# A change to a kernel

A Trainium2 kernel in raw Bass. Each change is traced through the code before it is run; then its result is given, and at the end why.

## The inputs

From the reference program:

~~~python
D_MODEL = 1024
BATCH = 1
SEQ = 512
DEPTH = 1
CHUNK = 64
MEM_LEN = 256
Q_BLOCK = 128
EPS = 1e-6
RET_HEADS = 4
RET_DK = D_MODEL // RET_HEADS
RET_DV = 2 * RET_DK
RET_THETA_BASE = 10000.0
DIFF_HEADS = 8
DIFF_DK = D_MODEL // (2 * DIFF_HEADS)
DIFF_DV = 2 * DIFF_DK
ROPE_THETA = 500000.0
ROT_DIM = DIFF_DK // 4
LAMBDA_INIT_SCALE = 0.1
MEM_HEADS = 4
MEM_DH = D_MODEL // MEM_HEADS
D_FF = 2816
N_BRANCHES = 3
RET_QK_W = RET_HEADS * RET_DK
RET_V_W = RET_HEADS * RET_DV
DIFF_QK_W = DIFF_HEADS * 2 * DIFF_DK
DIFF_V_W = DIFF_HEADS * DIFF_DV
MEM_Q_W = MEM_HEADS * MEM_DH
GATE_W = N_BRANCHES * D_MODEL
IN_SPLITS = (RET_QK_W, RET_QK_W, RET_V_W, RET_V_W, DIFF_QK_W, DIFF_QK_W, DIFF_V_W, MEM_Q_W, GATE_W)
D_IN = int(sum(IN_SPLITS))
IN_OFFSETS = tuple(int(o) for o in np.cumsum(IN_SPLITS)[:-1])
DEPTH_2 = 2
A_HEADS = 4
A_DK = 128
A_DV = 128
CONV_K = 4
B_HEADS = 4
B_DK = 128
B_DV = 128
C_HEADS = 16
C_KV_HEADS = 4
C_GROUP = C_HEADS // C_KV_HEADS
C_HD = 64
def setup_inputs(seed=0):
    out = dict(first_inputs(seed))
    for name, value in second_inputs(seed + 1).items():
        if name != "x":
            out[name + "_2"] = value
    return out
def setup_inputs(seed=0):
    import zlib
    import numpy as np
    out = dict(_drawn_inputs(seed))
    spreads = {}
    factors = {'b_gate': 8.0,
     'mem_norm': 8.0,
     'mem_q_norm': 8.0,
     'mem_k_norm': 8.0,
     'i_bias_b_2': 200.0,
     'diff_q_norm': 7.387,
     'diff_k_norm': 8.0,
     'diff_lambda_q1': 6.206,
     'diff_lambda_k1': 8.0,
     'diff_lambda_q2': 6.114,
     'diff_lambda_k2': 8.0,
     'diff_subln': 6.778,
     'ffn2_norm': 7.231,
     'sinks_c_2': 2.765}
    for name, (base, spread) in spreads.items():
        noise = np.random.default_rng([zlib.crc32(name.encode()), seed]).standard_normal(out[name].shape)
        drawn = base * np.exp(spread * noise) if base else spread * noise
        out[name] = __import__('jax').numpy.asarray(drawn.astype(out[name].dtype))
    for name, factor in factors.items():
        out[name] = (out[name] * factor).astype(out[name].dtype)
    return out
~~~

## The kernel

This version passes the check below. Parts that the changes do not touch are left out, as marked.

~~~python
from contextlib import ExitStack
import math
import numpy as np
import concourse.bass as bass
from concourse import mybir
F32 = mybir.dt.float32
F32R = mybir.dt.float32r
I32 = mybir.dt.int32
ALU = mybir.AluOpType
ACT = mybir.ActivationFunctionType
AX = mybir.AxisListType.X
T = 512
D = 1024
EPS = 1e-6
PT = 4
RR = 4
RS = 6
NTMP = 7
AHEAD = 1
NSLOT = 20
NSM = 640
LAM_INIT = 0.8 - 0.6 * math.exp(-0.3 * 0)
C_ID, C_ONE, C_TRI, C_MD, C_BAND, C_B2, C_INV, C_LV = 0, 128, 256, 384, 512, 768, 770, 776
C_I64 = C_LV + 6 * 64
NCST = C_I64 + 64
# ... lines 26 to 61 left out
def _cols(a, n):
    return np.ascontiguousarray(np.asarray(a).reshape(n, 128).T)
def _rep(a, n):
    return np.broadcast_to(np.asarray(a).reshape(1, n), (128, n))
QORDER = [(8 * p + j, 8 * p + 4 + j) for p in range(2) for j in range(4)]
DPAIR = [i + 8 if i < 8 else i - 8 if i < 16 else i for i in range(32)]
SPAIR = [i ^ 16 for i in range(32)]
def head_cols(c0):
    return [(c0 + d, 1, 16) for d in (0, 32, 16, 48)]
def in_pairs(a):
    return np.concatenate([a[c:c + n] for c, _, n in head_cols(0)])
LAMS = ("diff_lambda_q1", "diff_lambda_k1", "diff_lambda_q2", "diff_lambda_k2")
def _bq(i):
    b = np.asarray(i["b_qkv_c_2"]).reshape(-1)
    out = np.zeros((128, 10), np.float32)
    for t, (a, c) in enumerate(QORDER):
        out[0:64, t] = in_pairs(b[64 * a:64 * a + 64])
        out[64:128, t] = in_pairs(b[64 * c:64 * c + 64])
    for t in (8, 9):
        for half in (0, 64):
            out[half:half + 64, t] = in_pairs(b[128 * t + half:128 * t + half + 64])
    return out
VEC = [
# ... lines 85 to 89 left out
    ("dq", 1, lambda i: np.tile(np.asarray(i["diff_q_norm"]).reshape(64, 1), (2, 1))),
    ("dk", 1, lambda i: np.tile(np.asarray(i["diff_k_norm"]).reshape(64, 1), (2, 1))),
    ("dqp", 1, lambda i: np.tile(np.asarray(i["diff_q_norm"]).reshape(64, 1)[DPAIR + list(range(32, 64))], (2, 1))),
    ("dkp", 1, lambda i: np.tile(np.asarray(i["diff_k_norm"]).reshape(64, 1)[DPAIR + list(range(32, 64))], (2, 1))),
# ... lines 94 to 112 left out
VOFF = {}
NVEC = 0
# ... lines 115 to 117 left out
KNOWN = {}
class Marks:
    def __init__(self, ctx, nc, known):
        self.ctx, self.nc, self.known = ctx, nc, known
        self.sems, self.count, self.value, self.step = {}, {}, {}, 0
    def sem(self, part):
        if part not in self.sems:
            self.sems[part] = self.ctx.enter_context(self.nc.semaphore(part))
        return self.sems[part]
    def up(self, engine, name, *i, by=1):
        part = engine + "_" + name.partition("_")[0]
        self.count[part] = self.count.get(part, 0) + by
        assert (name, *i) not in self.value, (name, *i)
        self.value[name, *i] = part, self.count[part], self.step
        return self.sem(part), by
    def at(self, name, *i):
        if not self.known:
            return self.sem("any"), 1
        part, count, _ = self.known[name, *i]
        return self.sem(part), count
    def step_of(self, name, *i):
        return self.known[name, *i][2] if self.known else 0
WARM = 14
WHOLE = ("n1", "nmix", "nff", "nfin", "na", "nr", "nf0", "nc1", "nf1")
GROUPS = [[0, 1]] + [list(range(g, g + 4)) for g in range(2, 22, 4)]
WG, WU, WD = ("ffn1_w_gate", "ffn2_w_gate"), ("ffn1_w_up", "ffn2_w_up"), ("ffn1_w_down", "ffn2_w_down")
O_RQ, O_RK, O_RV, O_RG, O_DQ, O_DK, O_DV, O_MQ, O_G = 0, 1024, 2048, 4096, 6144, 7168, 8192, 9216, 10240
BOFF = 2056
MQS = (0, 1, 4, 2, 3, 5, 6, 7)
SLOT = [dict(q=0, k=1, v=2, T=3, qd=4, L=5, at=6, U=7, X=8), dict(q=9, k=10, v=11, T=12, qd=13, L=14, at=15, U=16, X=17),
# ... lines 148 to 187 left out
        before = f[:2] if f[0][0] == "r_out" else f[:1]
# ... lines 189 to 221 left out
def plan_ab():
# ... lines 223 to 228 left out
    def pair(a, b, fills, xs):
# ... lines 230 to 244 left out
        return out
    def ml(h, first=True):
        return ([("m_q", h), ("m_k", h), ("m_og", h)] if first else []) + [
            ("m_w", h), ("m_sc", h, 0), ("m_sc", h, 1), ("m_sc", h, 2), ("m_sc", h, 3), ("m_nd", h), ("m_f", h), ("m_fin", h)]
# ... lines 249 to 254 left out
    fa.sort(key=lambda t: t[0])
# ... lines 256 to 261 left out
def plan_mixout(n, w):
    return [("to", n, m) for m in range(8)]
# ... lines 264 to 296 left out
def plan():
    p = plan_ffn(0) + plan_ret() + plan_diff() + plan_mem() + plan_ffn(1) + plan_ab()
    p += [("o_open", "w_out_ab_2", k) for k in (0, 1, 2, 4, 5, 6, 7, 3)] + [("ple", 0, 0)] + [("to", "nab", m) for m in range(8)]
    p += plan_feed(0, "nab", "nf0", "ns0")
    p += plan_swa() + [("ple", 1, 0)] + [("to", "nco", m) for m in range(8)]
    return p + plan_feed(1, "nco", "nf1", "ns1")
# ... lines 303 to 332 left out
STEPS = split(plan())
def between(a, b):
    return STEPS[STEPS.index(a):STEPS.index(b)] if b else STEPS[STEPS.index(a):]
ORDER = [
# ... lines 337 to 440 left out
PLAN = (between(STEPS[0], ("d_v", 0))
# ... lines 442 to 455 left out
LATE = {
# ... lines 457 to 490 left out
def turns(engine):
    place = {s: n + LATE[engine][s] + math.copysign(0.5, LATE[engine][s]) if s in LATE[engine] else n for n, s in enumerate(PLAN)}
    return sorted((p, min(n, math.floor(p)), s) for n, (s, p) in enumerate(place.items()))
MUL, ADD, SUB, MAX, MIN, POW = ALU.mult, ALU.add, ALU.subtract, ALU.max, ALU.min, ALU.pow
TWO_PI_HI, TWO_PI_MID = 6.28125, float(np.float32(0.0019350051879882812))
TURN = (TWO_PI_HI, TWO_PI_MID, float(2 * math.pi - TWO_PI_HI - TWO_PI_MID))
PI_LO = float(np.float32(3.1415925))
MAGIC = 12582912.0
def program(nc, x_in, mem_in, p_in, pos1, pos2, lam_in, vec_in, cst_in, dm_in, wst, out, total, dry=False):
    blocks = []
    with ExitStack() as ctx:
        sb = lambda n, s, d=F32: ctx.enter_context(nc.sbuf_tensor(n, s, d))
        PS = ctx.enter_context(nc.psum_tensor("PS", [128, 8, 512], F32))
        X = sb("X", [128, 8, T])
        HH, HL = sb("HH", [128, 8, T], F32R), sb("HL", [128, 8, T], F32R)
        AH, AL = sb("AH", [128, 8, T], F32R), sb("AL", [128, 8, T], F32R)
        ACC = sb("ACC", [128, 8, T])
        AR = sb("AR", [128, NSLOT, T])
        RAW = sb("RAW", [128, RR, PT * 128])
        WH, WL = sb("WH", [128, RS, PT * 128], F32R), sb("WL", [128, RS, PT * 128], F32R)
        CST = sb("CST", [128, NCST])
        TAB = sb("TAB", [128, 4, T])
        VC = sb("VC", [128, NVEC])
        TMP = sb("TMP", [128, NTMP, T])
        SM = sb("SM", [128, NSM])
        LAM = sb("LAM", [128, 8])
        RBT = sb("RBT", [128, T + 256])
        RB, RBM = RBT[:, 0:T], RBT[:, T:T + 256]
        SC = sb("SC", [128, 16, 16])
        SR = sb("SR", [128, 4, 16])
        Z = sb("Z", [128, 6, 32])
        marks = Marks(ctx, nc, {} if dry else KNOWN)
        at = marks.at
# ... lines 524 to 526 left out
        vcol = lambda k, i=0: VC[:, VOFF[k] + i:VOFF[k] + i + 1]
        one1, neghalf, b2 = vcol("one"), vcol("neghalf"), CST[:, C_B2:C_B2 + 2]
        lam, nlam = LAM[:, :], LAM[:, 5:6]
        quarter = lambda ap, i: ap[:, 128 * i:128 * i + 128]
# ... lines 531 to 533 left out
        DM = AR[:, 16:20, :].rearrange("p a t -> p (a t)")
# ... lines 535 to 544 left out
        lv_t = lambda h: half(slot(h, "T"), 0)
        p_sum = lambda h: ar((18, 19, 5, 14)[h])
        convs = [tuple(s[1:]) for s in PLAN if s[0] == "c"]
        conv_before = dict(zip(convs[2:], convs))
        conv_out = lambda h, j: tmp(1 - convs.index((h, j)) % 2)
        place = {}
        def small(stage, key, n):
            if (stage, key) not in place:
                place[stage, key] = place.get(stage, 0)
                place[stage] = place[stage, key] + n
                assert place[stage] <= NSM, (stage, key)
            a = place[stage, key]
            return SM[:, a:a + n]
        NORM = {"n1": ("a", 1 / D, 8, 4, 1, 1.0), "nmix": ("b", 1 / D, 8, 4, 1, 1.0), "nmem": ("c", 1 / D, 8, 2, 1, 1.0),
                "nff": ("d", 1 / D, 8, 4, 1, 1.0), "nfin": ("e", 1 / D, 8, 4, 1, 1.0), "na": ("e", 1 / D, 8, 4, 1, 1.0)}
        for n_ in ("nab", "nf0", "ns0", "nc1", "nco", "nf1", "ns1"):
            NORM[n_] = ("f" if n_ in ("nab", "nf0", "ns0", "nc1") else "h", 1 / D, 8, 4, 1, 1.0)
        for h_ in range(4):
            NORM["nr", h_] = ("b", 1 / 512, 4, 4, 1, 1.0)
            NORM["nq", h_] = NORM["nk", h_] = ("e", 1.0, 1, 4, 1, 1.0)
            NORM["no", h_] = ("e", 1 / 128, 1, 4, 1, 1.0)
            NORM["nml", h_] = ("e", 1 / 128, 1, 4, 1, 1.0)
        for h_ in range(8):
            NORM["nd", h_] = ("b", 1 / 64, 2, 4, 4, 1.0)
            NORM["nt", h_] = ("b", 1 / 128, 1, 4, 1, 1.0 - LAM_INIT)
        NORM["nqm"] = ("c", 1 / 256, 4, 4, 4, 1.0)
        NORM["nkm"] = ("c", 1 / 256, 4, 2, 4, 1.0)
        def last(n):
            return NORM[n][2] - (1 if (n if isinstance(n, str) else n[0]) in WHOLE else 2)
        def nw(n):
            st, _, _, nt, ncol, _ = NORM[n]
            key = n if isinstance(n, str) else (n[0], n[1] % 2)
            return small(st, key, 3 * nt * ncol).rearrange("p (a c) -> p a c", a=3)
        def nwt(n, a):
            return nw(n)[:, a, :].rearrange("p (t c) -> p t c", t=NORM[n][3])
        def nr(n):
            return nwt(n, 1)
        mem_gain = small("c", "mem_gain", 2)
        eps_mix = small("b", "eps_mix", 16).rearrange("p (t c) -> p t c", c=4)
        def d_stats(h):
            return small("b", ("d_st", h % 2), 32).rearrange("p (t c) -> p t c", t=4)
        def nsum(n):
            key = ("sum", n[0], n[1] % 2)
            return small(NORM[n][0], key, NORM[n][3] * NORM[n][4]).rearrange("p (t c) -> p t c", t=NORM[n][3])
        def nq_eps(h):
            return small("e", ("nq_eps", h), 4).rearrange("p (t c) -> p t c", c=1)
        def grown(n, k):
            return {"nab": ("square", "nf0", k), "nco": ("square", "nf1", k), "ns0": ("gate_kept", 0, k), "ns1": ("gate_kept", 1, k)}[n]
        def behind(k):
            return ([k - 1] if k else []) + ([7] if k == 7 else [])
        def added(l, m):
            return ("x_ple", 1, m) if l else ("lo", "nc1", m)
        def sq(n, k):
            if n == "n1":
                return ar(k)
            s, a, b = {"na": (0, 1, 2), "nmem": (6, 0, 1), "nf0": (0, 1, 2), "nf1": (0, 1, 2), "nc1": (0, 1, 2)}.get(n, (6, 4, 5))
            return tmp(s if k == 0 else (a, b)[(k - 1) % 2])
        bank_of, last_out, given, turn, lent = {}, [None] * 8, [0] * 8, [0], {}
        started = []
        def lend(label):
            i = min(range(8), key=lambda b: (marks.step_of(*last_out[b]) if last_out[b] else -1, given[b]))
            turn[0] += 1
            given[i] = turn[0]
            before, last_out[i], bank_of[label] = last_out[i], label, i
            return [before] if before else []
        def psum(*label):
            return PS[:, bank_of[label], :]
        def tensor(e):
            def up(name, *i):
                return marks.up("pe", name, *i)
            def bank(*label):
                for mark in lend(label):
                    e.wait_ge(*at(*mark))
                return PS[:, bank_of[label], :]
            def block(name, l, rows, cols):
                i = len(blocks)
                p, c = i // PT, (i % PT) * 128
                blocks.append((name, l, rows, cols))
                if i % PT == 0:
                    e.wait_ge(*at("panel_hi", p))
                return i, WH[:, p % RS, c:c + 128], WL[:, p % RS, c:c + 128]
            def mm(o, l, r, a, z):
                return e.matmul(o, l, r, start=a, stop=z, skip_group_check=True)
            def mm3(o, w, xh, xl, a, z, need_lo=None):
                i, h, lo = w
                first = mm(o, h, xh, a, False)
                if i % PT == 0 and i:
                    first.then_inc(*up("panel_used", i // PT - 1))
                if need_lo:
                    e.wait_ge(*at(*need_lo))
                mm(o, h, xl, False, False)
                if i % PT == 0:
                    e.wait_ge(*at("panel_lo", i // PT))
                return mm(o, lo, xh, False, z)
            def lin(done, label, name, l, cols, ks, opd="H", need=None, n=T, rows=0, rowlist=None):
                o = bank(*label)[:, 0:n]
                hh, ll = (HH, HL) if opd == "H" else (AH, AL)
                for j, k in enumerate(ks):
                    w = block(name, l, rowlist[j] if rowlist else [(rows + 128 * j, 1, 128)], cols)
                    hi, lo = need(k) if need else (None, None)
                    if hi:
                        e.wait_ge(*at(*hi))
                    z = mm3(o, w, hh[:, k, 0:n], ll[:, k, 0:n], j == 0, j == len(ks) - 1, lo)
                z.then_inc(*up("mm", *done))
            def row_of(outs, k, first, last, tiles, opd, need=None, done=None, rowlist=None):
                hh, ll = (HH, HL) if opd == "H" else (AH, AL)
                for j, (o, (name, l, cols)) in enumerate(zip(outs, tiles)):
                    w = block(name, l, rowlist[k] if rowlist else [(128 * k, 1, 128)], cols)
                    hi, lo = need if need and j == 0 else (None, None)
                    if hi:
                        e.wait_ge(*at(*hi))
                    z = mm3(o, w, hh[:, k, :], ll[:, k, :], first, last, lo)
                if done:
                    z.then_inc(*up("mm", *done))
            def tok_row(outs, k, name, l, col, ncol, opd, first, last, done=None):
                hh, ll = (HH, HL) if opd == "H" else (AH, AL)
                ws = [block(name, l, [(128 * k, 1, 128)], [(col + 128 * j, 1, 128)]) for j in range(ncol // 128)]
# ... lines 662 to 665 left out
                if i % PT == 0:
                    e.wait_ge(*at("panel_lo", p))
                for t, o in enumerate(outs):
                    xh, xl = hh[:, k, 128 * t:128 * t + 128], ll[:, k, 128 * t:128 * t + 128]
                    a = mm(o[:, 0:ncol], xh, wh, first, False)
                    if t == 0 and i % PT == 0 and i:
                        a.then_inc(*up("panel_used", p - 1))
                    mm(o[:, 0:ncol], xh, wl, False, False)
                    z = mm(o[:, 0:ncol], xl, wh, False, last)
                if done:
                    z.then_inc(*up("mm", *done))
            def columns(o, col, q, ind, first, nt=4):
                for t in range(nt):
                    z = mm(o[:, 64 * t + col:64 * t + col + ind.shape[1]], quarter(q, t), ind, first and t == 0, True)
                return z
            def across(o, q):
                for t in range(4):
                    z = e.transpose(quarter(o, t), quarter(q, t), ident)
                return z
            def turned(label, done, src, n=4):
                o = bank(*label)
                for t in range(n):
                    z = e.transpose(quarter(o, t), src(t), ident)
                z.then_inc(*up("mm", *done))
            def spread(n, label, done, col=0):
                e.wait_ge(*at("factor", n))
                r = nr(n)
                turned(label, done, lambda t: r[:, t, col:col + 1].to_broadcast([128, 128]), NORM[n][3])
            cc = lambda c0, n=128: [(c0, 1, n)]
            opened = {}
            sel = lambda h: CST[0:4, C_ID + h:C_ID + h + 1].to_broadcast([4, 128])
            e.wait_ge(*at("warm"))
            for _ in range(WARM):
                z = mm(PS[:, 7, 0:128], quarter(ar(19), 0), quarter(ar(19), 0), True, True)
            z.then_inc(*up("mm", "warm"))
            for marks.step, (kind, *i) in enumerate(PLAN):
                started.append(-(-len(blocks) // PT))
                if kind == "fac":
                    n = i[0]
                    K = NORM[n][2]
                    o = bank("var", n)
                    e.wait_ge(*at("gathered_fin" if n in ("nfin", "n1") else "gathered", n, last(n)))
                    z = columns(o, 0, sq(n, 0), one1, True, NORM[n][3])
                    if last(n) < K - 1:
                        e.wait_ge(*at("square", n, K - 1))
                        z = columns(o, 0, sq(n, K - 1), one1, False, NORM[n][3])
                    z.then_inc(*up("mm", "fac", n))
                elif kind == "bc":
                    spread(i[0], ("rb", i[0]), ("bc", i[0]))
                elif kind == "f_open":
                    f, k = i
                    n = ("n1", "nff")[f]
                    if k == 0:
                        opened[kind] = [bank(w, f, m) for m in (0, 1) for w in ("gate", "up")]
                    tiles = [(w[f], 0, cc(128 * m)) for m in (0, 1) for w in (WG, WU)]
                    row_of(opened[kind], k, k == 0, k == 7, tiles, "H", (("hi", n, k), ("lo", n, k)), ("f_open", f) if k == 7 else None)
                elif kind == "f_extra":
                    lin(("gate", i[0], 2), ("gate", i[0], 2), WG[i[0]], 0, cc(256), range(8))
                elif kind == "f_up":
                    f, gi, j, m = i
                    if m > 1:
                        if m > 2:
                            lin(("gate", f, m), ("gate", f, m), WG[f], 0, cc(128 * m), range(8))
                        lin(("up", f, m), ("up", f, m), WU[f], 0, cc(128 * m), range(8))
                elif kind == "f_down":
                    f, gi, m = i
                    g = GROUPS[gi]
                    lin(("down", f, gi, m), ("x_ffn", f, gi, m), WD[f], 0, cc(128 * m), [4 * (gi % 2) + j for j in range(len(g))], "A",
                        (lambda k: (("act_hi", f, g[k % 4]), ("act_lo", f, g[k % 4]))) if m == 0 else None, rows=128 * g[0])
                elif kind == "r_open":
                    k = i[0]
                    if k == 0:
                        opened[kind] = [bank("r_even", 0, 0), bank("r_odd", 0, 0), bank("r_even", 0, 1)]
                    tiles = [("w_in", 0, [(O_RQ, 2, 128)]), ("w_in", 0, [(O_RQ + 1, 2, 128)]), ("w_in", 0, [(O_RK, 2, 128)])]
                    row_of(opened[kind], k, k == 0, k == 7, tiles, "H", (("hi", "nmix", k), ("lo", "nmix", k)), ("r_lin", 0, 2) if k == 7 else None)
                elif kind == "r_lin":
                    h, j = i
                    lin(("r_lin", h, j), (("r_even", "r_odd")[j % 2], h, j // 2), "w_in", 0,
                        [((O_RQ, O_RK)[j // 2] + 256 * h + j % 2, 2, 128)], range(8))
                elif kind == "r_v":
                    h, k = i
                    if k == 0:
                        opened[kind] = [bank("r_v", h, t) for t in range(4)]
                    tok_row(opened[kind], k, "w_in", 0, O_RV + 512 * h, 512, "H", k == 0, k == 7, ("r_v", h) if k == 7 else None)
                elif kind == "r_sc":
                    h, j = i
                    n = 512 - 128 * j
                    o = bank("r_sc", h, j)[:, 0:n]
                    if j == 0:
                        e.wait_ge(*at("rotated", h, 1))
                    mm(o, quarter(ar(2), j), ar(0)[:, 128 * j:512], True, False)
                    mm(o, quarter(ar(3), j), ar(1)[:, 128 * j:512], False, True).then_inc(*up("mm", "r_sc", h, j))
                elif kind == "r_pv":
                    h, m = i
# ... lines 760 to 770 left out
                elif kind == "r_fac":
                    n = ("nr", i[0])
                    o = bank("var", n)
                    e.wait_ge(*at("gathered", n, last(n)))
                    across(o, sq(n, 0)).then_inc(*up("mm", "fac", n))
                elif kind == "r_fin":
                    spread(("nr", i[0]), ("r_normed", i[0], 3), ("r_fin", i[0]))
                elif kind == "r_out":
                    h, m = i
# ... lines 780 to 790 left out
                elif kind == "d_f":
                    h = i[0]
                    o = bank("d_wide", h)
                    e.wait_ge(*at("d_square", h, 0))
                    across(o, tmp(4)).then_inc(*up("mm", "d_across", h))
                    o = bank("d_added", h, 1)
                    e.wait_ge(*at("d_square", h, 1))
                    across(o, tmp(5)).then_inc(*up("mm", "fac", ("nd", h)))
                elif kind == "d_vt":
                    h = i[0]
# ... lines 801 to 806 left out
                elif kind == "d_sc":
                    h, q = i
                    nk = 128 * (q + 1)
                    for r in range(2):
# ... lines 811 to 814 left out
                        mm(o[:, 0:nk], ar(2 * (h % 2))[lo:lo + 64, 128 * q:128 * q + 128], ar(2 * (h % 2) + 1)[lo:lo + 64, 0:nk],
                           True, True).then_inc(*up("mm", "d_sc", h, q, r))
                elif kind == "d_turn":
                    h, q = i
# ... lines 819 to 828 left out
                elif kind == "d_t1":
                    n = ("nt", i[0])
                    o = bank("var", n)
                    e.wait_ge(*at("do_square", i[0]))
                    across(o, tmp(1)).then_inc(*up("mm", "fac", n))
                elif kind == "d_t2":
                    spread(("nt", i[0]), ("do_normed", i[0]), ("d_t2", i[0]))
                elif kind == "mq":
                    m = i[0]
                    lin(("mq", m), ("mq", m), "w_in", 0, cc(O_MQ + 128 * m), range(8))
                    if m > 1 and m % 2 == 0:
# ... lines 840 to 842 left out
                        e.wait_ge(*at("mq_pair", p))
                        columns(opened["nqm"], p, tmp(2 + 2 * (p % 2)), one1, p == 0).then_inc(*up("mm", "mq_sum", p))
                elif kind == "nqm":
                    e.wait_ge(*at("mq_pair", 3))
                    columns(opened["nqm"], 3, tmp(4), one1, False).then_inc(*up("mm", "mq_sum", 3))
                elif kind == "mg":
                    br, m = i
# ... lines 850 to 855 left out
                elif kind == "mkl":
# ... lines 857 to 859 left out
                    if m and m % 2 == 0:
# ... lines 861 to 863 left out
                        e.wait_ge(*at("mk_pair", p))
                        columns(opened["nkm"], p, tmp(2 + 2 * (p % 2)), one1, p == 0, 2).then_inc(*up("mm", "mk_sum", p))
                elif kind == "nkm":
                    e.wait_ge(*at("mk_pair", 3))
                    columns(opened["nkm"], 3, tmp(4), one1, False, 2).then_inc(*up("mm", "mk_sum", 3))
                elif kind == "mkn":
                    spread("nkm", ("mk_normed", i[0], 1), ("mkn", i[0]), i[0])
# ... lines 871 to 917 left out
                elif kind == "gs":
                    o = bank("gs_exp", 2)
                    e.wait_ge(*at("g_logs"))
                    mm(o[:, 0:16], tri, SC[:, 1, :], True, True)
                    mm(o[:, 16:32], ones, SC[:, 1, :], True, True).then_inc(*up("mm", "gs"))
                elif kind == "gr" and i[0] == 0:
                    b1, bb = bank("gr_b"), bank("gr_sum")
# ... lines 925 to 941 left out
                elif kind in ("fk", "fq"):
                    n = ("n" + kind[1], i[0])
                    o = bank("var", n)
                    e.wait_ge(*at("c_square", i[0], int(kind == "fk")))
                    across(o, tmp(2 + int(kind == "fk"))).then_inc(*up("mm", "fac", n))
                elif kind == "n":
                    spread(("nk", i[0]), ("k_normed", i[0]), ("n", i[0]))
# ... lines 949 to 981 left out
                elif kind == "l":
                    h, lv, part = i
                    c, T_, U_, X_ = lv_c(h), lv_t(h), lv_u(h), lv_x(h)
                    L, U = as4(slot(h, "L")), as4(slot(h, "U"))
# ... lines 986 to 1033 left out
                elif kind == "s":
                    h, t, part = i
                    vn, St, wT = slot(h, "q"), slot(h, "v"), slot(h, "L")
                    if part == 0:
                        o = bank("v_new", h, t)
                        e.wait_ge(*at("state", h, t - 1))
                        mm(o[:, 0:128], quarter(wT, t), quarter(St, t - 1), True, True).then_inc(*up("mm", "s", h, t))
                    else:
                        e.wait_ge(*at("v_new", h, t))
                        if t < 3:
                            o = bank("state", h, t)
                            mm(o[:, 0:128], quarter(slot(h, "k"), t), quarter(vn, t), True, True).then_inc(*up("mm", "kv", h, t))
                elif kind == "o":
                    h = i[0]
# ... lines 1048 to 1056 left out
                elif kind == "zf":
                    h = i[0]
                    o = bank("var", ("no", h))
                    e.wait_ge(*at("d_out_square", h))
                    across(o, slot(h, "L")).then_inc(*up("mm", "fac", ("no", h)))
                elif kind == "fin":
                    spread(("no", i[0]), ("d_out_normed", i[0]), ("fin", i[0]))
# ... lines 1064 to 1072 left out
                elif kind == "m_w":
                    h = i[0]
                    o = bank("m_dif", h, 3)
                    if h == 0:
                        e.wait_ge(*at("gr_exp"))
                    mm(o, sel(h), ACC[0:4, 0, :], True, True).then_inc(*up("mm", "m_w", h))
                elif kind == "m_sc":
                    h, j = i
                    o = bank("m_p", h, j)
                    if j == 0:
                        e.wait_ge(*at("m_k", h))
                    mm(o[:, 0:512 - 128 * j], quarter(tab(2), j), acc(7)[:, 128 * j:T], True, True).then_inc(*up("mm", "m_sc", h, j))
                elif kind == "m_n":
                    h = i[0]
# ... lines 1087 to 1099 left out
                elif kind == "m_f":
                    n = ("nml", i[0])
                    o = bank("var", n)
                    e.wait_ge(*at("m_square", i[0]))
                    across(o, acc(7)).then_inc(*up("mm", "fac", n))
                elif kind == "m_fin":
                    spread(("nml", i[0]), ("m_normed", i[0]), ("m_fin", i[0]))
# ... lines 1107 to 1173 left out
                elif kind == "ss":
                    u, ip = i[0] // 2, i[0] % 2
                    kt = ar(8 + u // 4)
                    for f in range(2):
# ... lines 1178 to 1180 left out
                        for q in (2 * ip, 2 * ip + 1):
                            w, k0 = (128, 0) if q == 0 else (256, 128 * (q - 1))
                            c0 = 256 * (q % 2) + 256 - w
                            z = mm(o[:, c0:c0 + w], ar(u)[lo:lo + 64, 128 * q:128 * q + 128], kt[lo:lo + 64, k0:k0 + w], True, True)
                        z.then_inc(*up("mm", "ss", i[0], f))
                elif kind == "st":
# ... lines 1187 to 1189 left out
                elif kind == "sp":
# ... lines 1191 to 1196 left out
                    for q in range(4):
                        for kk in range(2):
                            for f in range(2):
                                g = 2 * (u // 4) + f
                                if q or kk:
                                    z = mm(o[64 * f:64 * f + 64, 128 * q:128 * q + 128], s_v[:, q - 1 + kk, 64 * g:64 * g + 64],
                                           pt[:, q, 128 * (2 * f + kk):128 * (2 * f + kk) + 128], kk == 0 or q == 0, kk == 1)
                    z.then_inc(*up("mm", "sp", u))
                    e.wait_ge(*at("s_rec", 2 * u + 1))
                    turned(("swa_rb", u), ("swa_rb", u), lambda t: quarter(s_rec(u), t))
            started.append(-(-len(blocks) // PT))
        SWA_COLS = [head_cols(64 * a) + head_cols(64 * c) for a, c in QORDER + [(16, 17), (18, 19)]]
        SWA_ROWS = [[(64 * a, 1, 64), (64 * c, 1, 64)] for a, c in QORDER]
        s_v = AR[:, 10:12, :].rearrange("p a t -> p (a t)").rearrange("p (t c) -> p t c", t=4)
        s_p = lambda n: (AR[:, 12 + 2 * (n % 4):14 + 2 * (n % 4), :] if n % 4 < 2 else ACC[:, 2 * (n % 4) - 4:2 * (n % 4) - 2, :]).rearrange(
            "p i (f c) -> p (i f) c", f=2)
        s_pt = lambda u: AR[:, 16:20, :] if u % 2 == 0 else ACC[:, 4:8, :]
        s_rec = lambda u: tmp((0, 1, 4, 6)[u % 4])
        def vector(e):
            def up(name, *i):
                return marks.up("dve", name, *i)
            def tt(o, a, b, op):
                return e.tensor_tensor(o, a, b, op)
            def ts(o, a, s1, s2, op0, op1=None):
                return e.tensor_scalar(o, a, s1, s2, op0, op1) if op1 is not None else e.tensor_scalar(o, a, s1, None, op0)
            def stt(o, a, s, b, op0, op1):
                return e.scalar_tensor_tensor(out=o, in0=a, scalar=s, in1=b, op0=op0, op1=op1)
            def sums(n):
                _, _, _, nt, nc_, _ = NORM[n]
                return psum("var", n)[:, 0:64 * nt].rearrange("p (t c) -> p t c", t=nt)[:, :, 0:nc_]
            def summed(n):
                e.wait_ge(*at("mm", "fac", n))
                e.reduce_sum(nsum(n)[:, :, 0], psum("var", n).rearrange("p (t c) -> p t c", c=128), AX).then_inc(*up("summed", n))
                e.wait_ge(*at("summed", n))
                return nsum(n)
            def d_added(h, j):
                o = psum(*(("d_added", h, 1) if j else ("d_wide", h))).rearrange("p (t g c) -> p t g c", t=4, g=2)
                e.wait_ge(*(at("mm", "fac", ("nd", h)) if j else at("mm", "d_across", h)))
                e.reduce_sum(nsum(("nd", h))[:, :, 2 * j:2 * j + 2], o, AX).then_inc(*up("d_added", h, j))
            def variance(n, done=None):
                mult = NORM[n][1]
                if n[0] in ("nr", "nk", "nd") and n[1] > 1:
                    e.wait_ge(*at("factor", (n[0], n[1] - 2)))
                if n[0] == "nd":
                    d_added(n[1], 0)
                    d_added(n[1], 1)
                    e.wait_ge(*at("d_added", n[1], 1))
                    stt(nwt(n, 0)[:, :, 2:4], nsum(n)[:, :, 2:4], mult, eps_mix[:, :, 2:4], MUL, ADD)
                    stt(nwt(n, 0)[:, :, 0:2], nsum(n)[:, :, 0:2], 64.0 * mult, eps_mix[:, :, 0:2], MUL, ADD).then_inc(*up("var", n))
                elif n[0] == "nq":
                    ts(nq_eps(n[1]), summed(n), 128.0 * EPS * mult, 128.0 * EPS * EPS, MUL, ADD).then_inc(*up("var", n))
                elif n[0] in ("nr", "nk"):
                    ts(nwt(n, 0), summed(n), mult, EPS, MUL, ADD).then_inc(*up("var", n))
                elif n == "nqm":
                    e.wait_ge(*at("mm", *done))
                    ts(nwt(n, 0), sums(n), 256.0 * mult, 256.0 * EPS, MUL, ADD).then_inc(*up("var", n))
                else:
                    e.wait_ge(*at("mm", *(done or ("fac", n))))
                    ts(nwt(n, 0), sums(n), mult, EPS, MUL, ADD).then_inc(*up("var", n))
            def scaled_variance(n, eps):
                post = NORM[n][5]
                if n[0] in ("nt", "no", "nml") and n[1] > 1:
                    e.wait_ge(*at("factor", (n[0], n[1] - 2)))
                if n == "na":
                    e.wait_ge(*at("mm", "fac", n))
                stt(nwt(n, 0), sums(n) if n == "na" else summed(n), NORM[n][1] / post ** 2, eps, MUL, ADD).then_inc(*up("var", n))
            def low(n, k, src, w):
                e.wait_ge(*at("hi", n, k))
                stt(HL[:, k, :], src, w, f32(HH[:, k, :]), MUL, SUB).then_inc(*up("lo", n, k))
            def gather(n, k):
                e.wait_ge(*at("square", n, k))
                if k > 1:
                    e.wait_ge(*at("gathered_fin", n, k - 1))
                tt(sq(n, 0), sq(n, 0), sq(n, k), ADD).then_inc(*up("gathered_fin", n, k))
            def masked(h, lv):
                mask = CST[:, C_LV + 64 * lv:C_LV + 64 * lv + 64].unsqueeze(1).to_broadcast([128, 4, 64])
                tt(lv_c(h), lv_l(h), mask, MUL).then_inc(*up("masked", h, lv))
            gains = lambda i: vcol("gains", i)
            bc4 = lambda k: VC[:, VOFF[k]:VOFF[k] + 4].unsqueeze(1).to_broadcast([128, 4, 4])
            v4 = lambda i: SC[:, i, :].rearrange("p (t h) -> p t h", t=4)
            z2 = lambda i: Z[:, i, :].rearrange("p (a t h) -> p a t h", a=2, t=4)
            of_head = lambda i, h: v4(i)[:, :, h:h + 1].to_broadcast([128, 4, 128])
            trib = tri.unsqueeze(1).to_broadcast([128, 4, 128])
            idb = CST[:, C_I64:C_I64 + 64].unsqueeze(1).to_broadcast([128, 4, 64])
            row = lambda i: ACC[0:4, i, :]
            e.wait_ge(*at("vec"))
            e.memset(quarter(ar(19), 0), 0.0).then_inc(*up("warm"))
            for marks.step, _, (kind, *i) in turns("vector"):
                if kind == "fac":
                    n = i[0]
                    if n == "na":
                        e.wait_ge(*at("nfin_eps"))
                        scaled_variance(n, nwt("na", 2))
                    else:
                        variance(n)
                    if n == "nfin":
                        e.wait_ge(*at("var", n))
                        ts(nwt("na", 2), nwt(n, 0), EPS, None, MUL).then_inc(*up("nfin_eps"))
                elif kind == "bc":
                    n = i[0]
                    e.wait_ge(*at("mm", "bc", n))
                    if n == "nmem":
                        e.tensor_copy(RBM, psum("rb", n)[:, 0:256]).then_inc(*up("rb", n))
                    elif n not in ("nab", "ns0", "nco", "ns1"):
                        e.tensor_copy(RB, psum("rb", n)).then_inc(*up("rb", n))
                    if n not in ("nab", "ns0", "nco", "ns1"):
                        e.wait_ge(*at("rb", n))
                elif kind == "f_open":
# ... lines 1305 to 1323 left out
                elif kind == "f_down":
# ... lines 1325 to 1332 left out
                    elif gi == 5:
                        if 0 < m <= last("nfin"):
                            gather("nfin", m)
                        e.wait_ge(*at("x_ffn", f, gi, m))
# ... lines 1337 to 1411 left out
                elif kind == "r_fin":
                    h = i[0]
                    e.wait_ge(*at("mm", "r_fin", h))
                    e.wait_ge(*at("square", ("nr", h), 3))
                    for m in range(4):
                        tt(ar(12 + m), ar(12 + m), psum("r_normed", h, 3), MUL).then_inc(*up("r_normed", h, m))
# ... lines 1418 to 1460 left out
                elif kind == "d_wide":
                    h = i[0]
                    key = psum("d_wide", h)[:, 0:256].rearrange("p (t c) -> p t c", t=4)[:, :, 0:2]
                    e.wait_ge(*at("root", h))
                    e.tensor_copy(key, nr(("nd", h))[:, :, 2:4]).then_inc(*up("d_key", h))
                    e.wait_ge(*at("d_key", h))
                    e.wait_ge(*(at("mm", "d_n", h - 1) if h else at("r_lo", 3, 3)))
# ... lines 1468 to 1482 left out
                elif kind == "d_sc":
# ... lines 1484 to 1486 left out
                    for r in range(2):
                        o = psum("d_exp", h, q, r)
                        e.wait_ge(*at("mm", "d_sc", h, q, r))
                        tt(o[:, nk - 128:nk], o[:, nk - 128:nk], CST[:, C_MD:C_MD + 128], ADD).then_inc(*up("d_mask", h, q, r))
                        e.wait_ge(*at("d_mask", h, q, r))
                        e.reduce_max(st[:, r:r + 1], o[:, 0:nk], AX).then_inc(*up("d_max", h, q, r))
                        e.wait_ge(*at("d_max", h, q, r))
                        e.wait_ge(*at("factor", ("nd", h)))
                        ts(st[:, 2 + r:3 + r], st[:, r:r + 1], nr(("nd", h))[:, q, r:r + 1], -1.0, MUL, MUL).then_inc(*up("d_neg", h, q, r))
                elif kind == "d_sm":
                    h, q = i
# ... lines 1498 to 1506 left out
                elif kind == "d_t1":
                    h = i[0]
                    n, den = ("nt", h), d_stats(h)[:, :, 4:5]
                    stt(nwt(n, 2), den, EPS / NORM[n][5] ** 2, den, MUL, MUL).then_inc(*up("den_eps", h))
                    e.wait_ge(*at("den_eps", h))
                    scaled_variance(n, nwt(n, 2))
# ... lines 1513 to 1554 left out
                elif kind == "ms":
# ... lines 1556 to 1560 left out
                    e.wait_ge(*at("factor", "nqm"))
                    ts(st[:, 1:2], st[:, 0:1], nr("nqm")[:, q, h:h + 1], -1.0, MUL, MUL).then_inc(*up("ms_neg", h, q))
                elif kind == "mx":
                    h, q = i
# ... lines 1565 to 1772 left out
                elif kind == "zf":
                    e.wait_ge(*at("var", ("nq", i[0])))
                    scaled_variance(("no", i[0]), nq_eps(i[0]))
                elif kind == "fin":
# ... lines 1777 to 1841 left out
                elif kind == "xs":
                    k = i[0]
                    if k == 0:
                        e.wait_ge(*at("mm", "xs"))
                        e.wait_ge(*at("square", "na", 7))
                    stt(x(k), x(k), vcol("fin", k), psum("x_fin", 7), MUL, MUL).then_inc(*up("x_fin", k))
                elif kind == "grow":
# ... lines 1849 to 1895 left out
                elif kind == "sq":
                    u = i[0]
                    e.wait_ge(*at("mm", "sl", 0 if u in (8, 9) else u))
                    tt(ar(u), psum("sq", u), RB, MUL).then_inc(*up("sq", u))
                elif kind == "sv":
                    if i[0] == 7:
# ... lines 1902 to 1961 left out
        def starts(s):
            n = -(-len(blocks) // PT)
            if PLAN[s][:2] == ("f_open", 0):
                return min(PLAN[s][2] + 3, RS)
            return min(n, started[s + 1] - 1 + RS)
        def scalar(e):
            def up(name, *i):
                return marks.up("act", name, *i)
            def act(o, a, f, bias=None, scale=1.0, accum=None):
                kw = {"scale": scale}
                if bias is not None:
                    kw["bias"] = bias
                if accum is not None:
                    kw["accum_out"] = accum
                return e.activation(o, a, f, **kw)
            def square(n, k, src, scale=1.0):
                nt = NORM[n][3]
                if k > 2 and n != "n1":
                    e.wait_ge(*at("gathered_fin" if n == "nfin" else "gathered", n, k - 2))
                act(sq(n, k)[:, 0:128 * nt], src, ACT.Square, scale=scale).then_inc(*up("square", n, k))
            def high(n, k, src, w):
                act(HH[:, k, :], src, ACT.Copy, scale=w).then_inc(*up("hi", n, k))
# ... lines 1984 to 1986 left out
            for marks.step, s, (kind, *i) in turns("scalar"):
# ... lines 1988 to 2035 left out
                elif kind == "r_v" and i[1] == 7:
# ... lines 2037 to 2042 left out
                    for t in range(4):
                        act(ar(4 + t), psum("r_v", h, t), ACT.Copy, scale=nr("nmix")[:, t, 0:1]).then_inc(*up("r_v", h, t))
                elif kind == "r_pv":
                    h, m = i
# ... lines 2047 to 2067 left out
                elif kind == "d_q":
                    h, j = i
                    e.wait_ge(*at("d_pair", h, j))
                    e.wait_ge(*at("mm", "fac", ("nd", h - 1) if h else ("nr", 3)))
                    act(tmp(4 + j), psum("d_roped", h, j), ACT.Square).then_inc(*up("d_square", h, j))
                elif kind == "d_vt":
# ... lines 2074 to 2077 left out
                elif kind == "d_sc":
# ... lines 2079 to 2085 left out
                    for r in range(2):
                        e.wait_ge(*at("d_neg", h, q, r))
                        act(ar(16 + 2 * (q % 2) + r)[:, 0:nk], psum("d_exp", h, q, r)[:, 0:nk], ACT.Exp, st[:, 2 + r:3 + r],
                            nr(("nd", h))[:, q, r:r + 1], st[:, 4 + r:5 + r]).then_inc(*up("d_exp", h, q, r))
                elif kind == "d_turn":
                    h, q = i
# ... lines 2092 to 2096 left out
                elif kind == "d_pv":
                    h = i[0]
                    e.wait_ge(*at("mm", "d_pv", h))
                    e.wait_ge(*(at("do_lo", h - 1) if h else at("mm", "fac", ("nr", 3))))
                    act(tmp(6), psum("d_o", h), ACT.Copy).then_inc(*up("d_o", h))
                    e.wait_ge(*at("d_o", h))
# ... lines 2103 to 2131 left out
                elif kind == "mv" and i[1] == 7:
# ... lines 2133 to 2136 left out
                    for t in range(2):
                        act(ar(12 + 2 * t + g), psum("mv", g, t), ACT.Copy, scale=nr("nmem")[:, t, 0:1]).then_inc(*up("mv", g, t))
                elif kind == "ms":
                    h, q = i
# ... lines 2141 to 2144 left out
                    elif q == 0:
                        e.wait_ge(*at("mem_lo", 7))
                    act(mem_p(q), psum("ms_exp", h, q)[:, 0:256], ACT.Exp, st[:, 1:2], nr("nqm")[:, q, h:h + 1], st[:, 2:3]).then_inc(*up("ms_exp", h, q))
                elif kind == "mt":
                    h, q = i
# ... lines 2150 to 2186 left out
                elif kind == "c":
# ... lines 2188 to 2192 left out
                    if j < 2:
                        e.wait_ge(*at("c_act", h, j))
                        if h:
                            e.wait_ge(*at("mm", "fac", (("nq", "nk")[j], h - 1)))
                        act(tmp(2 + j), slot(h, "qkv"[j]), ACT.Square).then_inc(*up("c_square", h, j))
                elif kind == "dec":
# ... lines 2199 to 2231 left out
                elif kind == "m_v" and i[1] == 7:
                    p = i[0]
                    e.wait_ge(*at("mm", "m_v", p))
                    e.wait_ge(*(at("mm", "m_num", 1) if p else at("factor", "na")))
                    for t in range(4):
                        act(m_value(t), psum("m_v", p, t)[:, 0:256], ACT.Copy, scale=nr("na")[:, t, 0:1]).then_inc(*up("m_v", p, t))
                elif kind == "m_w":
                    h = i[0]
# ... lines 2240 to 2323 left out
                elif kind == "sq":
                    u = i[0]
                    e.wait_ge(*at("sq", u))
                    act(ar(u), ar(u), ACT.Identity, bias=vcol("bq", u)).then_inc(*up("s_bias", u))
                elif kind == "ss":
# ... lines 2329 to 2348 left out
        def gpsimd(e):
            def up(name, *i):
                return marks.up("pool", name, *i)
            def tt(o, a, b, op):
                return e.tensor_tensor(o, a, b, op)
            def gather(n, k):
                e.wait_ge(*at("square", n, k))
                if k > 1:
                    e.wait_ge(*at("gathered", n, k - 1))
                w = 128 * NORM[n][3]
                tt(sq(n, 0)[:, 0:w], sq(n, 0)[:, 0:w], sq(n, k)[:, 0:w], ADD).then_inc(*up("gathered", n, k))
            def power(n):
                w, nc_ = nw(n), NORM[n][3] * NORM[n][4]
                e.wait_ge(*at("var", n))
                if n[0] == "nd":
                    for c in (2, 0):
                        z = tt(nwt(n, 1)[:, :, c:c + 2], nwt(n, 0)[:, :, c:c + 2], neghalf.unsqueeze(2).to_broadcast([128, 4, 2]), POW)
                        z.then_inc(*(up("root", n[1]) if c else up("factor", n)))
                else:
                    tt(w[:, 1, :], w[:, 0, :], neghalf.to_broadcast([128, nc_]), POW).then_inc(*up("factor", n))
# ... lines 2369 to 2474 left out
            def land(name, *i):
                return marks.up("dma", name, *i, by=16)
# ... lines 2477 to 2480 left out
            def panel(p):
                if p >= RR:
                    e.wait_ge(*at("panel_lo", p - RR))
                e.dma_start(RAW[:, p % RR, :], wst[p]).then_inc(*land(f"raw{p % RR}", p))
# ... lines 2485 to 2548 left out
def _declare(bacc, npan):
    nc = bacc.Bacc("TRN2", target_bir_lowering=False, num_devices=1)
    shapes = {
        "x": ((D, T), F32), "mem": ((D, 256), F32), "p": ((2, 256, T), F32), "pos1": ((128, T), I32),
        "pos2": ((128, T), I32), "lam": ((128, 256), F32), "vec": ((128, NVEC), F32), "cst": ((128, NCST), F32), "dm": ((128, 2048), F32),
        "wst": ((max(npan, 1), 128, PT * 128), F32),
    }
    args = [nc.dram_tensor(f"in_{k}", s, d, kind="ExternalInput").ap() for k, (s, d) in shapes.items()]
    args.append(nc.dram_tensor("out_0", (D, T), F32, kind="ExternalOutput").ap())
    return nc, args
# ... lines 2559 to 2583 left out
~~~

## The check

Each version is built for the chip and then run in the instruction-level simulator with its race detector on. The run must end, and the outputs must be finite and agree with the reference within bounds. A version can fail by a data race, a semaphore race, a deadlock, NaN or inf, wrong values, a read of memory that it has not written, or a refusal by the build. The simulator fills memory that was never written with NaN and refuses most reads of bytes that still belong to an earlier tile. The race detector takes semaphore waits and drains, with what follows from them, as order. Queue order serves between TensorE's matmuls and transposes, except in the row-tile case below; on another engine it does not order a compute instruction's write after an earlier compute instruction's read, whatever the distance. It also counts as data races, when nothing orders them, two engines on one PSUM bank and 32-partition quadrant, reads included; two matmuls from different row tiles of one tiling mode into one bank and quadrant; and two Pool instructions in which different Q7 cores both read or both write the same 16 partitions, the cores being counted from each operand's start partition. A wait on an engine's compute instruction covers its earlier compute instructions. Most reads of SBUF or PSUM bytes last written under another tensor's name are refused, padding included.

## Change 1, to the kernel above

~~~diff
--- before.py
+++ after.py
@@ -584,7 +584,7 @@
         def d_stats(h):
             return small("b", ("d_st", h % 2), 32).rearrange("p (t c) -> p t c", t=4)
         def nsum(n):
-            key = ("sum", n[0], n[1] % 2)
+            key = ("sum", n) if isinstance(n, str) else ("sum", n[0], n[1] % 2)
             return small(NORM[n][0], key, NORM[n][3] * NORM[n][4]).rearrange("p (t c) -> p t c", t=NORM[n][3])
         def nq_eps(h):
             return small("e", ("nq_eps", h), 4).rearrange("p (t c) -> p t c", c=1)
@@ -705,11 +705,12 @@
                     K = NORM[n][2]
                     o = bank("var", n)
                     e.wait_ge(*at("gathered_fin" if n in ("nfin", "n1") else "gathered", n, last(n)))
-                    z = columns(o, 0, sq(n, 0), one1, True, NORM[n][3])
-                    if last(n) < K - 1:
+                    if last(n) == K - 1:
+                        across(o, sq(n, 0)).then_inc(*up("mm", "fac", n))
+                    else:
+                        columns(o, 0, sq(n, 0), one1, True, NORM[n][3])
                         e.wait_ge(*at("square", n, K - 1))
-                        z = columns(o, 0, sq(n, K - 1), one1, False, NORM[n][3])
-                    z.then_inc(*up("mm", "fac", n))
+                        columns(o, 0, sq(n, K - 1), one1, False, NORM[n][3]).then_inc(*up("mm", "fac", n))
                 elif kind == "bc":
                     spread(i[0], ("rb", i[0]), ("bc", i[0]))
                 elif kind == "f_open":
@@ -1245,7 +1246,7 @@
                     stt(nwt(n, 0)[:, :, 0:2], nsum(n)[:, :, 0:2], 64.0 * mult, eps_mix[:, :, 0:2], MUL, ADD).then_inc(*up("var", n))
                 elif n[0] == "nq":
                     ts(nq_eps(n[1]), summed(n), 128.0 * EPS * mult, 128.0 * EPS * EPS, MUL, ADD).then_inc(*up("var", n))
-                elif n[0] in ("nr", "nk"):
+                elif last(n) == NORM[n][2] - 1:
                     ts(nwt(n, 0), summed(n), mult, EPS, MUL, ADD).then_inc(*up("var", n))
                 elif n == "nqm":
                     e.wait_ge(*at("mm", *done))
@@ -1257,9 +1258,7 @@
                 post = NORM[n][5]
                 if n[0] in ("nt", "no", "nml") and n[1] > 1:
                     e.wait_ge(*at("factor", (n[0], n[1] - 2)))
-                if n == "na":
-                    e.wait_ge(*at("mm", "fac", n))
-                stt(nwt(n, 0), sums(n) if n == "na" else summed(n), NORM[n][1] / post ** 2, eps, MUL, ADD).then_inc(*up("var", n))
+                stt(nwt(n, 0), summed(n), NORM[n][1] / post ** 2, eps, MUL, ADD).then_inc(*up("var", n))
             def low(n, k, src, w):
                 e.wait_ge(*at("hi", n, k))
                 stt(HL[:, k, :], src, w, f32(HH[:, k, :]), MUL, SUB).then_inc(*up("lo", n, k))
~~~

### Trace

1. The diff, hunk by hunk.
- `nsum` gets a key for string names, `("sum", n)`, and so a new region in `SM`.
- PE `fac`: when `last(n) == K - 1`, four transposes fill all 512 columns of the `("var", n)` bank. Otherwise the old `columns` form stays. Both increment `("mm", "fac", n)`.
- Vector `variance`: the test `n[0] in ("nr", "nk")` becomes `last(n) == NORM[n][2] - 1`. It chooses between `summed(n)` and the later branches that read `sums(n)`.
- Vector `scaled_variance`: the special case for `na` goes, together with its wait on `("mm", "fac", n)`, and every name reads `summed(n)`.

2. Which names does the new test select? `last(n)` is K minus 1 for names in `WHOLE` and K minus 2 for the others.
- `n1`, `nmix`, `nff`, `nfin`, `na`, `nf0`, `nc1`, `nf1`: K=8, last=7, so 7 == 7 and they are selected.
- `nmem`, `nab`, `ns0`, `nco`, `ns1`: last=6, so they keep `columns`.
- `nqm`, `nkm`: K=4, last=2, against 3, so they are not selected.
- `("nr", h)`: K=4 and "nr" is in `WHOLE`, so last=3 and it is selected, as before.
- `("nk", h)`: K=1 and "nk" is not in `WHOLE`, so last=-1 against 0. It is not selected, although the old line named it.

3. Do producer and consumer still agree for string names? Take `nmix`. PE runs `across(o, sq(n, 0))`, so column 128t+c on partition p holds the gathered square at row c for token 128t+p. `reduce_sum` over `rearrange("p (t c) -> p t c", c=128)` then gives [128, 4], the sum over all 128 rows for each token, which is what `columns` with `one1` gave. For `nmem`, `columns` writes columns 0 and 64 with nt=2 and `sums` reads exactly those. The two sides match.

4. `nsum` for a string: `NORM[n][3] * NORM[n][4]` is 4 floats for every selected name, and the destination slice `[:, :, 0]` is [128, 4]. The old key would have used the characters n[0] and n[1] % 2 and failed, so the new key is needed. Growth is 16 bytes a name and `small` asserts the 640 limit; the full stage total cannot be formed from the printed lines. Stages overlay one another from offset 0. For instance, n1's sum at 12:16 of stage a lies under `eps_mix` at 0:16 of stage b. The writer of `eps_mix` is left out, so its order stays open.

5. The wait removed for `na`: does it go missing? `summed(n)` itself begins with `e.wait_ge(*at("mm", "fac", n))`, and waits on `("summed", n)` before handing over the result. The `nfin_eps` wait is still in the vector `fac` branch. That wait is replaced one for one.

6. `across` reads `ident`, whereas `columns` read `one1` from `VC`. For `n1` this is PE's first printed use of the identity: earlier PE waits for `warm`, whose vector producer waited for `vec`, and then for `gathered_fin`. Whether the `CST` load is already ordered by then depends on left-out lines. The later `spread` waits for `factor` before it uses `ident`, and nothing printed shows a `cst` wait on either path. This remains a possible fault and is not established.

7. PSUM for the wider write: `bank("var", n)` lends a whole 2 KiB bank and waits for the previous label's release. The transposes cover 4×128 = 512 fp32, exactly that bank. VectorE reads after `("mm", "fac", n)`, and the label's release mark `("var", n)` comes from an instruction that waits for `summed`. Engine order inside the bank is therefore closed for the selected names.

8. Now `("nk", h)` through `variance`. Step 2 makes the `elif` false. `n[0] == "nq"` and `n == "nqm"` are false too, so the last branch runs: `e.wait_ge(*at("mm", *(done or ("fac", n))))`, then `ts(nwt(n, 0), sums(n), mult, EPS, MUL, ADD)`. The call site is left out, but the printed guard `n[0] in ("nr", "nk", "nd")` and the old branch show that this function serves `nk`.

9. What is in that bank? PE's `fk` branch is unchanged: `across(o, tmp(2 + int(kind == "fk")))`, that is, transposes of `tmp(3)`. `sums` takes `[:, 0:256]` as four groups of 64 and column 0 of each, so columns 0, 64, 128 and 192:
- t=0: feature 0 squared, block 0.
- t=1: feature 64 squared, still block 0.
- t=2: feature 0 squared, block 1.
- t=3: feature 64 squared, block 1.

No sum over 128 features is taken, and blocks 1 to 3 take values of another block's tokens. The bytes were written and the wait on `fac` orders the read, so neither a race nor an unwritten read arises here. `("var", n)` is still marked, so `power` and the bank's next user proceed.

10. Size of the error. `nk` has mult 1.0: the correct variance is the sum of 128 squares plus 1e-6, which gives the key unit length. Now `power` raises one square plus 1e-6 to -0.5. With 128 features of similar size, a key's length becomes about 11. It is far more where the sampled element lies near zero, with the factor itself capped at 1000. The factor is always finite, because the argument is at least 1e-6.

11. Where does it go? `spread(("nk", i[0]), ("k_normed", i[0]), ...)` scales the keys of all four heads. They feed the masked levels `lv_c`, `lv_l` and `lv_u` of a triangular inverse, then the state recurrence, in which `v_new` is formed from `wT` and the previous `St`, and `kv` from the keys. Such a recurrence is tame for unit keys. With squared key length above 100, each token can multiply the state component along the key by a large factor instead of shrinking it. Random overlaps of some tenths still leave a growth of several times per token. Over 64-wide blocks, and four blocks of 128 tokens, that passes 3e38 readily unless decay is strong. The decay and level code is partly left out, so the exact magnitude is not fixed by the printed lines. Inf, then inf minus inf or inf times zero, is the likely course; the softer alternative is finite wrong output.

12. Weighing. The misrouted `nk` is certain on every schedule, and no printed line restores the sum. The possible identity order in step 6 and the stage overlay in step 4 rest on unseen lines and rank below it. Between the two forms of the numeric failure, the unnormalised keys in the chunk inverse and recurrence make overflow somewhat likelier than bounded wrong values. The forecast is that the version fails, with inf or NaN met on the way and plain wrong values as the nearest alternative.

Verdict before the run: it produces NaN or inf (chance of passing: 3 in 100).

### Result

The version produced NaN or inf.

~~~text
NonfiniteError: PS has 20 nonfinite elements, 0.06103515625%
~~~

## Trying a fix

Steps 8 to 11 found it: `("nk", h)` reaches `sums`. `PS` in the message is the PSUM tensor; 20 elements at 0.06103515625% make a view of 32768, or 128 by 256, likely one from the key recurrence. `nk` must select `summed(n)` again, beside the new test.

~~~diff
--- before.py
+++ after.py
@@ -1247,5 +1247,5 @@
                 elif n[0] == "nq":
                     ts(nq_eps(n[1]), summed(n), 128.0 * EPS * mult, 128.0 * EPS * EPS, MUL, ADD).then_inc(*up("var", n))
-                elif last(n) == NORM[n][2] - 1:
+                elif n[0] == "nk" or last(n) == NORM[n][2] - 1:
                     ts(nwt(n, 0), summed(n), mult, EPS, MUL, ADD).then_inc(*up("var", n))
                 elif n == "nqm":
~~~

`fk` fills the bank with transposes and `summed(n)` again adds all 128 columns of each block, so the keys regain unit length. The whole-sum string names keep their new path, and `nmem`, `nab` and the others with `last(n) == 6` keep `columns`. No mark or `SM` region is added beyond the change. What remains open is the stage overlays in `SM` that come after the `nk` keys, where a race could have been hidden. Chance of passing: 85 in 100.

The patched version passed the check.

The pass confirms that sending `nk` back to `summed(n)` cures the fault, and that the new `across` path and the string sums hold under the check. It does not show which product went nonfinite; placing the 128 by 256 view in the key recurrence guessed at left-out lines. The patched version was not run on a chip. Against change 1 the patch brings back, for `nk`, the `("sum", "nk", ...)` regions in `SM`, the `("summed", ("nk", h))` marks and the waits on them. The try's sentence that no mark or `SM` region is added holds only against the kernel before the change, which had all of these. The patch gives up no other part of the change.

## Why change 1 failed

A consumer must read the layout that its producer writes; the rule comes from the code, where `sums` fits `columns` and `summed` fits `across`. Before the change the list `("nr", "nk")` protected these lines by naming `nk` outright, whatever its `last(n)`. A chip would execute the same wrong arithmetic, so its result would be harmed too; not run.

The trace in hindsight. The deciding step was the comparison in step 2, -1 against 0 for `("nk", h)`, followed through in steps 8 and 9. Step 11 rested on left-out level and decay code, so its overflow path was a reasoned guess; the message confirms nonfinite values in PSUM but not which product made them. The doubts in steps 4 and 6, the overlay with `eps_mix` and the order of the identity load, are settled for the simulator: the patched version keeps both the string sums and the new `across` and passes.

To carry over. When a list of names in a reader's branch is replaced by a computed condition, evaluate the condition for every name formerly listed, boundary sizes such as K=1 included, and compare each reader with the layout its producer still writes.
